# A change to a kernel

A Trainium2 kernel in raw Bass. Each change is traced through the code before it is run; then its result is given, and at the end why.

## The inputs

From the reference program:

~~~python
D_MODEL = 2048
BATCH = 1
SEQ = 256
DEPTH = 1
GRID_W = 64
MIX_WIDTH = D_MODEL
CONV_WIDTH = MIX_WIDTH // 2
NA_HEADS = 16
NA_HEAD_DIM = (MIX_WIDTH - CONV_WIDTH) // NA_HEADS
NA_WIDTH = NA_HEADS * NA_HEAD_DIM
CONV_KERNEL = 31
WIN_ROWS_MAX = 8
WIN_COLS = 16
D_FF = 4 * D_MODEL
IN_COLS = 2 * CONV_WIDTH + 3 * NA_WIDTH
RMS_EPS = 1e-6
LN_EPS = 1e-5
NEG_INF = -1e30
MLA_HEADS = 16
Q_LORA = 512
KV_LORA = 512
QK_NOPE = 128
QK_ROPE = 64
V_HEAD = 128
QK_HEAD = QK_NOPE + QK_ROPE
ROPE_THETA = 10000.0
Q_BLOCK = 128
SGU_WIDTH = D_MODEL
SGU_GROUPS = 8
SGU_GROUP_DIM = SGU_WIDTH // SGU_GROUPS
CHUNK = 128
PEER_HEADS = 8
N_KEYS = 128
N_EXPERTS = N_KEYS * N_KEYS
PEER_TOPK = 16
KEY_DIM = 128
TOKEN_BLOCK = 128
EPS = 1e-6
OFF_CQ = Q_LORA
OFF_CKV = OFF_CQ + KV_LORA
OFF_KPE = OFF_CKV + QK_ROPE
OFF_SGU = OFF_KPE + 2 * SGU_WIDTH
IN_COLS_2 = OFF_SGU + 2 * D_MODEL
_drawn_inputs = setup_inputs
def setup_inputs(seed=0):
    out = dict(first_inputs(seed))
    for name, value in second_inputs(seed + 1).items():
        if name != "x":
            out[name + "_2"] = value
    return out
def setup_inputs(seed=0):
    import zlib
    import numpy as np
    out = dict(_drawn_inputs(seed))
    spreads = {}
    factors = {'b_dw': 3.148,
     'conv_ln_b': 4.581,
     'rpb': 6.706,
     'g_norm1_2': 2.685,
     'g_q_a_2': 8.0,
     'g_kv_a_2': 5.564,
     'sgu_ln_g_2': 5.312,
     'sgu_ln_b_2': 26.381,
     'b_spatial_2': 3.853,
     'b_gate_2': 22.818,
     'g_norm2_2': 8.0}
    for name, (base, spread) in spreads.items():
        noise = np.random.default_rng([zlib.crc32(name.encode()), seed]).standard_normal(out[name].shape)
        drawn = base * np.exp(spread * noise) if base else spread * noise
        out[name] = __import__('jax').numpy.asarray(drawn.astype(out[name].dtype))
    for name, factor in factors.items():
        out[name] = (out[name] * factor).astype(out[name].dtype)
    return out
~~~

## The kernel

This version passes the check below. Parts that the changes do not touch are left out, as marked.

~~~python
from contextlib import ExitStack
import concourse.bass as bass
import numpy as np
from concourse import mybir
F32 = mybir.dt.float32
F32R = mybir.dt.float32r
I32 = mybir.dt.int32
U32 = mybir.dt.uint32
ACT = mybir.ActivationFunctionType
ALU = mybir.AluOpType
AX = mybir.AxisListType
P = 128
T = 256
NH = T // P
D = 2048
DC = D // P
CW = D // 2
CC = CW // P
TAPS = 31
PADT = T + TAPS - 1
HEADS, HD = 16, 64
GRID_W, WR, WC = 64, 8, 16
# ... lines 23 to 26 left out
QK = NOPE + ROPE
LC = LORA // P
GROUPS, GD = 8, 256
PH, NKEYS, TOPK = 8, 128, 16
PICKS = PH * TOPK
RING = 4
KPE_W = 256
GR = 8
NEG = -1e30
C_ID, C_NA, C_CAUSAL, C_TRIL, C_FREQ, C_IOTA = 0, 128, 384, 512, 640, 672
# ... lines 37 to 45 left out
VEC_ROWS = _at
# ... lines 47 to 68 left out
        for instruction in instructions:
# ... lines 70 to 72 left out
class Core:
# ... lines 74 to 77 left out
        self.outs = 0
# ... lines 79 to 82 left out
        self.at = (nc.sbuf_base + 31) // 32 * 32
# ... lines 84 to 93 left out
        self.ps = ctx.enter_context(nc.psum_tensor("ps", [P, 8, 512], F32))
        self.landed = [sem(f"slab_landed{i}") for i in range(RING)]
        self.high_ready = sem("high_ready")
        self.low_ready = sem("low_ready")
        self.slabs_used = sem("slabs_used")
        self.outs_free = sem("outs_free")
        self.factor = self.small[:, 40:42]
        self.ident = self.const[:, C_ID:C_ID + P]
        self.arena = self.at
    def place(self, name, shape, dt=F32, at=None):
        at = self.at if at is None else self.arena + at
        size = 4 * int(np.prod(shape[1:]))
        self.at = at + (size + 31) // 32 * 32
        return self.nc.alloc_sbuf_tensor_at(name, shape, dt, offset=at)
    def scratch(self, at, *buffers):
        self.at = self.arena + at
# ... lines 110 to 112 left out
    def new(self, *names):
        self.stage += 1
        sems = [self.nc.alloc_semaphore(f"{n}_{self.stage}") for n in names]
        self.past += sems
        return sems
# ... lines 118 to 130 left out
    def load_slab(self, sp, dma, tile, i, first=False):
        if not first:
            sp.wait_ge(self.low_ready, (tile - 1) * (2 * RING) + (2 * i + 2))
        src = dma(i)
# ... lines 135 to 149 left out
    def multiply_slab(self, pe, tile, i, out, th, tl, chunk, start, stop, w=512):
        mm = self.nc.tensor.matmul
# ... lines 152 to 163 left out
def tile_view(w, col, width=512):
    rows = w.rearrange("(s c p) n -> s p c n", c=4, p=P)
# ... lines 166 to 180 left out
def dense(core, name, n, source, evacuate, nexts, w=512, dve_slab=None, before=None,
          act_tile=None, dve_tile=None, act_slab=None, pool_part=None, after_slab=None, pe_slab=None, block=None, p0=0):
    nc, base, outs = core.nc, core.tiles, core.outs
    split = core.ahead
    core.ahead = 1 if nexts is not None else 0
# ... lines 186 to 289 left out
def transpose_split(core, src, chunks, hi, lo, sems, scale=None):
# ... lines 291 to 331 left out
def first_norm_stage(core, gain_name, scratch):
    nc, x = core.nc, core.x
    NQ, W = 4, D // 4
    with ExitStack() as local:
        core.local = local
# ... lines 337 to 344 left out
        def _(act):
            for q in range(NQ):
                act_part(act, 4 * q, 4 * q + 4)
                for half in range(NH):
                    n = NQ * half + q
                    nc.scalar.activation(squares[:, (n % 4) * W:(n % 4 + 1) * W], x[:, half, q * W:(q + 1) * W], ACT.Square,
                                         accum_out=parts[:, n:n + 1]).then_inc(x_sums, 1)
# ... lines 352 to 365 left out
def residual_tile_stage(core, block, gained, gained_when, eps, gain_name, junk, nexts=None, evacuate=None, next_w=512):
    nc, base, outs, x = core.nc, core.tiles, core.outs, core.x
    core.ahead = 1
# ... lines 369 to 416 left out
    def _(act):
# ... lines 418 to 421 left out
        def squares(q):
            act.wait_ge(x_ready, 2 * q + 2)
            for half in range(NH):
                if q:
                    act.wait_ge(x_sums, 2 * q - 1 + half)
                nc.scalar.activation(junk[:, half, :], x[:, half, cols(q)], ACT.Square,
                                     accum_out=parts_x[:, 4 * half + q:4 * half + q + 1]).then_inc(x_sums, 1)
# ... lines 429 to 481 left out
def setup_stage(core, ins, first, turned_taps):
    nc = core.nc
    with ExitStack() as local:
        core.local = local
        const_in, rows_in, taps_in, x_in, turned, copied = core.new(
            "const_in", "rows_in", "taps_in", "x_in", "turned", "copied")
        rows, taps = core.scratch(0, ("vec_rows", [VEC_ROWS, P]), ("taps_rows", [TAPS, CW]))
# ... lines 489 to 508 left out
        def _(act):
            for name, n in VECS:
                at = VEC_AT[name]
                src = ins[name][0]
                if len(src.shape) == 1:
                    src = src.rearrange("(c p) -> c p", p=P)
# ... lines 515 to 525 left out
def split_stage(core, src, chunks, hi, lo, scale=None):
    nc = core.nc
    with ExitStack() as local:
        core.local = local
# ... lines 530 to 535 left out
def mlp_stage(core, block, w_up, w_down, gain_row, gains, total, gained, nexts, scratch, junk):
    nc, base, outs = core.nc, core.tiles - 1, core.outs - 1
# ... lines 538 to 541 left out
    done, core.ahead, LAST = RING + core.ahead, 1, QUARTERS - 1
# ... lines 543 to 546 left out
    with ExitStack() as local:
        core.local = local
# ... lines 549 to 593 left out
        def _(act):
# ... lines 595 to 605 left out
            def square(n):
                act.wait_ge(core.outs_free, (LAST * (2 * NT) + outs + NT + n) * 2 + 6)
                for half in range(NH):
                    if n:
                        act.wait_ge(summed, 2 * n - 1 + half)
                    nc.scalar.activation(junk[:, half, :], total[:, half, n * 512:(n + 1) * 512], ACT.Square,
                                         accum_out=parts[:, 4 * half + n:4 * half + n + 1]).then_inc(summed, 1)
# ... lines 613 to 640 left out
        def _(dve):
# ... lines 642 to 654 left out
            def scale(n):
                dve.wait_ge(core.outs_free, (LAST * (2 * NT) + outs + NT + n) * 2 + 6)
# ... lines 657 to 689 left out
def load_biases(sp, rpb, bias, biases_in, n):
    row, k = n // ROWS, n % ROWS
    half, r = row // (P // GRID_W), row % (P // GRID_W)
    src = bass.AP(rpb.tensor, (WR - 1 + k - row) * (2 * WC - 1) + WC - GRID_W,
                  [[1, GRID_W], [(2 * WR - 1) * (2 * WC - 1), HEADS], [1, GRID_W]])
    dst = bias[r * GRID_W:(r + 1) * GRID_W, :, half, k * GRID_W:(k + 1) * GRID_W]
    sp.dma_start(dst, src).then_inc(biases_in[half], 16)
# ... lines 697 to 711 left out
        at = (0 if t < 4 else 2 * CW) + t % 4 * T
# ... lines 713 to 716 left out
def mixing_stage(core, block, w_in, w_out, rpb, gain_row, nexts, b):
    nc, base, outs = core.nc, core.tiles, core.outs
    split, core.ahead = core.ahead, 1
    scale, side = HD ** -0.5, (TAPS - 1) // 2
# ... lines 721 to 770 left out
    def _(pool):
# ... lines 772 to 775 left out
        for half in range(NH):
            pool.wait_ge(biases_in[half], 16 * ROWS * NH)
            for h in range(0, HEADS, 2):
                pool.wait_ge(core.slabs_used, (6 + 4 * half + h // 4) + 3)
# ... lines 780 to 784 left out
    def _(pe):
        mm, turn = nc.tensor.matmul, nc.tensor.transpose
# ... lines 787 to 848 left out
        for s in range(MIX_SLABS):
            t, r = mixing_slab(s)
            if r == 0:
                pe.wait_ge(core.outs_free, (t + outs) * 2 + 2)
# ... lines 853 to 870 left out
    def _(act):
        def read_out(t):
            act.wait_ge(*used(t))
            for half in range(NH):
                f = core.factor[:, half:half + 1]
                if t < 4:
                    if t >= 2:
                        act.wait_ge(gated_turned, t - 1)
                    nc.scalar.activation(b.raw[:, t % 2, half, T:], bank(t, half)[:, T:], ACT.Sigmoid,
                                         scale=f).then_inc(gates_ready, 1)
                elif t < 8:
# ... lines 882 to 885 left out
                    nc.scalar.activation(b.raw[:, t % 2, half, :], bank(t, half), ACT.Copy, scale=f).then_inc(core.outs_free, 1)
                else:
                    nc.scalar.activation(b.v[:, half, (t - 8) * 512:(t - 7) * 512], bank(t, half), ACT.Copy,
                                         scale=f).then_inc(core.outs_free, 1)
# ... lines 890 to 893 left out
        def lay_heads(u):
            act.wait_ge(qk_turned, u + 1)
            nc.scalar.copy(b.qk[:, u, :, :], core.ps[:, 4, :].rearrange("p (c t) -> p c t", c=2)).then_inc(qk_laid, 1)
        def lay_probs(h):
            act.wait_ge(probs_turned, h + 1)
            nc.scalar.copy(b.bias[:, h, :, :], core.ps[:, 6, :].rearrange("p (k t) -> p k t", k=2)).then_inc(probs_laid, 1)
        def exponents(h):
            act.wait_ge(peaked, h + 1)
            for half in range(NH):
                nc.scalar.activation(b.s[:, h % 2, half, :], b.s[:, h % 2, half, :], ACT.Exp,
                                     bias=b.peak[:, h % 2, half:half + 1],
                                     accum_out=b.total[:, h, half:half + 1]).then_inc(exps, 1)
# ... lines 906 to 914 left out
        def conv_high(g):
            act.wait_ge(silu, g + 1)
            nc.scalar.copy(chunks(core.th, g), chunks(b.conv, g)).then_inc(c_high, 1)
        def attended_high(g):
            act.wait_ge(mixed, g + 1)
            nc.scalar.copy(core.th[:, CC + 2 * g:CC + 2 * g + 2, :], mix_bank(g)).then_inc(a_high, 1)
# ... lines 921 to 925 left out
        def sums(t):
            act.wait_ge(*used(t))
            if t > IN_TILES:
                act.wait_ge(core.outs_free, (t + outs) * 2 + 4)
            square(t, 1).then_inc(summed, 1)
            act.wait_ge(scaled, t - IN_TILES + 1)
            square(t, 0).then_inc(core.outs_free, 1)
# ... lines 933 to 965 left out
    def _(dve):
        tt = nc.vector.tensor_tensor
        def gate(t):
            for half in range(NH):
                dve.wait_ge(gates_ready, 2 * t + half + 1)
                o = b.raw[:, t % 2, half, T:]
                nc.vector.scalar_tensor_tensor(out=o, in0=bank(t, half)[:, 0:T], scalar=core.factor[:, half:half + 1], in1=o,
                                               op0=ALU.mult, op1=ALU.mult).then_inc(core.outs_free, 1)
# ... lines 974 to 988 left out
        def mask_and_peak(h):
# ... lines 990 to 997 left out
            nc.vector.scalar_tensor_tensor(out=o, in0=i, scalar=scale, in1=m, op0=ALU.mult, op1=ALU.add).then_inc(masked, 1)
# ... lines 999 to 1043 left out
        def branch_scale(t):
# ... lines 1045 to 1049 left out
            tt(b.mix[:, 1, cols(t)], bank(t, 1), b.gains[:, cols(t)], ALU.mult).then_inc(core.outs_free, 1)
# ... lines 1051 to 1094 left out
def latent_hooks(core, lat, ch, cl, kr, cos, sin, positions, junk, few):
# ... lines 1096 to 1102 left out
    outs = core.outs
# ... lines 1104 to 1120 left out
    def by_scalar(act, slab):
        if slab < 2:
            act.wait_ge(core.outs_free, outs * 2 + 4)
            for j in (2 * slab, 2 * slab + 1):
                nc.scalar.activation(squares[:, j, :], latent(j), ACT.Square, accum_out=ms[:, j:j + 1]).then_inc(sums, 1)
# ... lines 1126 to 1128 left out
        if 7 <= slab < 11:
            for c in (2 * slab - 14, 2 * slab - 13):
                act.wait_ge(turned, c + 1)
                nc.scalar.activation(ch[:, c, :], bank(c), ACT.Copy, scale=core.v("g_q_a_2", c)).then_inc(high, 1)
# ... lines 1133 to 1136 left out
        if slab == 15:
            act.wait_ge(kr_turned, 1)
            nc.scalar.copy(kr[0:ROPE, :], core.ps[0:ROPE, 4, 0:T]).then_inc(kr_read, 1)
# ... lines 1140 to 1205 left out
def latent_dense(core, source, ch, cl, q, kv, nexts):
    nc, base, outs = core.nc, core.tiles, core.outs
    split, core.ahead = core.ahead, 1
    with nc.Block() as block:
# ... lines 1210 to 1219 left out
        def _(pe):
            for part in range(2):
                with pe.Fori(0, 2) as u:
                    for i in range(RING):
                        tile = u + (base + 2 * part)
                        pe.wait_ge(core.outs_free, u * 8 + (outs + 8 * part + i) * 2 + 2)
                        core.multiply_slab(pe, tile, i, 2 * (i % 2), ch, cl, LC * part, True, True, width(8 * part))
        @block.scalar
        def _(act):
            def read_out(s):
                act.wait_ge(core.slabs_used, base * RING + s + 3)
                w = width(s)
                o = q[:, :, s * w:(s + 1) * w] if s < 8 else kv[:, :, (s - 8) * w:(s - 7) * w]
                for half in range(NH):
                    nc.scalar.copy(o[:, half], core.ps[:, 2 * (s % 2) + half, 0:w]).then_inc(core.outs_free, 1)
# ... lines 1235 to 1248 left out
def sgu_hooks(core, u, v, w, g_rows, b_rows, w_in, g_in, b_in, scratch):
    nc = core.nc
    outs = core.outs
# ... lines 1252 to 1254 left out
    wt, junk = core.scratch(scratch, ("w_spatial_t", [P, GROUPS, P]), ("junk", [P, D]))
# ... lines 1256 to 1277 left out
    def by_scalar(act, slab):
        if slab == 0:
            act.wait_ge(core.outs_free, outs * 2 + 4)
            nc.scalar.activation(junk[:], v[:, 0, :], ACT.Identity, accum_out=mean[:, 0:1]).then_inc(sums, 1)
        if slab in (2, 3):
            act.wait_ge(sums, slab - 1)
            act.wait_ge(centred, slab - 1)
            nc.scalar.activation(junk[:], v[:, slab - 2, :], ACT.Square, accum_out=ms[:, slab - 2:slab - 1]).then_inc(sums, 1)
# ... lines 1286 to 1288 left out
    def mix(dve, g):
        dve.wait_ge(mixed, g + 1)
        dve.wait_ge(core.outs_free, (g // 2 + outs) * 2 + 6)
# ... lines 1292 to 1296 left out
    def by_vector(dve, slab, step=[]):
# ... lines 1298 to 1300 left out
        if slab == 0:
            dve.wait_ge(core.outs_free, outs * 2 + 4)
# ... lines 1303 to 1339 left out
def gates_and_heads_stage(core, source, b_gate, q, kv, kr, cos, sin, masks, ob, nexts, scratch, few):
    nc, base, outs = core.nc, core.tiles, core.outs
    split, core.ahead = core.ahead, 1
# ... lines 1343 to 1345 left out
    scale = QK ** -0.5
    width = 3 * P
    spans = ((0, P), (P, T))
    with ExitStack() as local:
        core.local = local
# ... lines 1351 to 1366 left out
        def _(sp):
            def load_b(t):
                if t >= 2:
                    sp.wait_ge(core.outs_free, (t - 2 + outs) * 2 + 6)
# ... lines 1371 to 1381 left out
        def _(pe):
            mm = nc.tensor.matmul
# ... lines 1384 to 1418 left out
            for slab in range(slabs):
                t, i = slab // RING, slab % RING
                if i == 0:
                    pe.wait_ge(core.outs_free, (t + outs) * 2 + 2)
# ... lines 1423 to 1430 left out
        def _(act):
            def step(k):
                act.wait_ge(stepped, k + 1)
                if k < HEADS:
                    nc.scalar.copy(qk_t[:], core.ps[:, 4, :]).then_inc(qk_copied, 1)
                h = k - 2
                if 0 <= h < HEADS:
                    nc.scalar.copy(pt[:], core.ps[:, 6, 0:width]).then_inc(probs_copied, 1)
                h = k - 1
                if 0 <= h < HEADS:
                    act.wait_ge(peaked, h + 1)
                    for half, (at, m) in enumerate(spans):
                        nc.scalar.activation(s[:, at:at + m], s[:, at:at + m], ACT.Exp, bias=peak[:, half:half + 1],
                                             accum_out=total[:, h, half:half + 1]).then_inc(exps, 1)
                h = k - 3
                if 0 <= h < HEADS:
                    act.wait_ge(inverted, h + 1)
                    act.wait_ge(qr_copied, min(k + 1, HEADS))
                    for half in range(NH):
                        nc.scalar.activation(key(h, half), core.ps[:, 7, half * VH:(half + 1) * VH], ACT.Copy,
                                             scale=inverse[:, h, half:half + 1]).then_inc(normed, 1)
            def open_gates(t):
                act.wait_ge(core.outs_free, (t + outs) * 2 + 6)
# ... lines 1454 to 1468 left out
        def _(dve):
# ... lines 1470 to 1476 left out
            def step(k):
# ... lines 1478 to 1481 left out
                if 0 <= h < HEADS:
                    dve.wait_ge(exps, 2 * h)
                    dve.wait_ge(masks_made, 3)
                    nc.vector.scalar_tensor_tensor(out=s[:], in0=core.ps[:, 5, 0:width], scalar=scale, in1=masks,
                                                   op0=ALU.mult, op1=ALU.add).then_inc(masked, 1)
                    dve.wait_ge(masked, h + 1)
                    for half, (at, m) in enumerate(spans):
# ... lines 1489 to 1494 left out
            def read_out(t):
                dve.wait_ge(b_in[t % 2], t // 2 * 16 + 16)
                dve.wait_ge(core.slabs_used, (t + base) * RING + (RING + 2))
# ... lines 1498 to 1501 left out
                for half in range(NH):
                    nc.vector.scalar_tensor_tensor(out=g[:, half, :], in0=core.ps[:, 2 * (t % 2) + half, :],
                                                   scalar=core.factor[:, half:half + 1], in1=pieces[:, t % 2],
                                                   op0=ALU.mult, op1=ALU.add).then_inc(core.outs_free, 1)
# ... lines 1506 to 1533 left out
    core.outs += n
def best_keys(core, dve, step, u, sub, b):
    half, h, v = u // PH, u % PH, core.nc.vector
# ... lines 1537 to 1541 left out
    step.all(*[v.max_index(b.best_at[:, s, 8:16], b.best[:, s, 8:16], b.rest[:, s, :]) for s in range(2)],
             v.tensor_tensor(b.cand[:].rearrange("p (a b) -> p a b", a=TOPK),
                             b.best[:, 0, :].unsqueeze(2).broadcast_to([P, TOPK, TOPK]),
                             b.best[:, 1, :].unsqueeze(1).broadcast_to([P, TOPK, TOPK]), ALU.add))
# ... lines 1546 to 1555 left out
def experts_of_pairs(core, dve, step, u, sub, b):
    v, wide = core.nc.vector, [P, TOPK, TOPK]
    hot = core.const[:, C_IOTA:C_IOTA + TOPK].unsqueeze(1).broadcast_to(wide)
# ... lines 1559 to 1562 left out
    where = slice(u * TOPK, (u + 1) * TOPK)
    step.all(*[v.tensor_reduce(b.keys_of[:, s, where], b.one_hot[:, s], AX.X, ALU.add) for s in range(2)])
    step.all(v.scalar_tensor_tensor(out=b.expert_f[:], in0=b.keys_of[:, 0, where], scalar=float(NKEYS),
                                    in1=b.keys_of[:, 1, where], op0=ALU.mult, op1=ALU.add))
    v.tensor_copy(b.index[:, where], b.expert_f[:]).then_inc(b.picked, 1)
class Named:
# ... lines 1569 to 1575 stand in the diff
    ).then_inc(p.landed[n % GR], 16)
def out_and_queries_stage(core, block, w_out, w_queries, gain_rows, keys_in_dram, x_home, peer_u, p):
    nc, base, outs = core.nc, core.tiles, core.outs
    split, core.ahead = core.ahead, 0
    x, W = core.x, 512
    ms, tmp, parts = core.small[:, 0:2], core.small[:, 4:6], core.small[:, 16:24]
    def gain(c):
        return core.v("g_norm2_2", c)
    def source(t):
        return tile_view(w_out, t * W) if t < 4 else tile_view(w_queries, (t - 4) * W)
    with ExitStack() as local:
        core.local = local
        (gains_in, keys_in, x_kept, x_turned, x_high, x_low, x_sums, mean_ready, rooted, factored, keys_turned,
# ... lines 1589 to 1595 stand in the diff
        def cols(q):
            return slice(q * W, (q + 1) * W)
        def bank(c):
            return core.ps[:, 4 + c % 4, 0:T]
        @block.sync
        def _(sp):
            sp.dma_start(p.gains[:], gain_rows.partition_broadcast(P)).then_inc(gains_in, 16)
            for t in range(1, 8):
                for i in range(RING):
                    core.load_slab(sp, source(t), base + t, i)
                if t == 4:
                    sp.wait_ge(core.slabs_used, (base + 4) * RING + 2)
                    sp.dma_start(p.keys[:], keys_in_dram).then_inc(keys_in, 16)
                if t == 5:
                    sp.wait_ge(core.outs_free, (3 + outs) * 2 + 6)
                    sp.dma_start(x_home.rearrange("(h p) d -> p h d", p=P), x[:]).then_inc(x_kept, 16)
        @block.tensor
        def _(pe):
            def turn_x(q):
                pe.wait_ge(core.outs_free, (q + outs) * 2 + 6)
                for c in range(4 * q, 4 * q + 4):
                    if q:
                        pe.wait_ge(x_low, c - 3)
                    for half in range(NH):
                        last = nc.tensor.transpose(bank(c)[:, half * P:(half + 1) * P], x[:, half, c * P:(c + 1) * P],
                                                   core.ident)
                    last.then_inc(x_turned, 1)
            def turn_keys():
                pe.wait_ge(keys_in, 16)
                for b in range(4):
                    pe.wait_ge(x_low, DC - 3 + b)
                    for j in range(4):
                        last = nc.tensor.transpose(core.ps[:, 4 + b, j * P:(j + 1) * P], p.keys[:, 4 * b + j, :], core.ident)
                    last.then_inc(keys_turned, 1)
            def query_slab(t, i):
                for k in range(4):
                    if k % 2 == 0:
                        pe.wait_ge(core.low_ready, (base + t) * (2 * RING) + (2 * i + k // 2 + 1))
# ... lines 1634 to 1640 left out
                last.then_inc(core.slabs_used, 1)
            def score(t):
                pe.wait_ge(core.outs_free, (4 + t + outs) * 2 + 6)
                pe.wait_ge(keys_copied, t + 1)
                if t:
                    pe.wait_ge(scores_out, 2 * t)
# ... lines 1647 to 1654 left out
            for s in range(8 * RING):
                t, i = s // RING, s % RING
                if i == 0:
                    pe.wait_ge(core.outs_free, (t + outs) * 2 + 2)
# ... lines 1659 to 1672 left out
        def _(act):
            def high(q):
                for c in range(4 * q, 4 * q + 4):
                    act.wait_ge(x_turned, c + 1)
                    nc.scalar.activation(p.th[:, c, :], bank(c), ACT.Copy, scale=gain(c)).then_inc(x_high, 1)
            def squares(q):
                act.wait_ge(core.outs_free, (q + outs) * 2 + 6)
                for half in range(NH):
                    n = NH * q + half
                    nc.scalar.activation(p.squares[:, n % 2, :], x[:, half, cols(q)], ACT.Square,
                                         accum_out=parts[:, 4 * half + q:4 * half + q + 1]).then_inc(x_sums, 1)
                    if n:
                        act.wait_ge(x_sums, n)
            def copy_keys():
                for b in range(4):
                    act.wait_ge(keys_turned, b + 1)
                    nc.scalar.copy(p.keys_t[:, 4 * b:4 * b + 4, :],
                                   core.ps[:, 4 + b, :].rearrange("p (j n) -> p j n", j=4)).then_inc(keys_copied, 1)
            def read_out(t):
                act.wait_ge(core.slabs_used, (t + 4 + base) * RING + (RING + 2))
                if t >= 2:
                    act.wait_ge(scored, 2 * (t - 1))
                for b in range(2):
                    nc.scalar.copy(p.queries_t[:, t % 2, 2 * b:2 * b + 2, :], core.ps[:, 2 * (t % 2) + b, :].rearrange(
                        "p (c t) -> p c t", c=2)).then_inc(core.outs_free, 1)
            def copy_scores(t):
                act.wait_ge(factored, 6)
                for half in range(NH):
                    act.wait_ge(scored, 2 * t + half + 1)
                    nc.scalar.activation(p.sub[:, half, 4 * t:4 * t + 4, :],
                                         core.ps[:, 4 + half, :].rearrange("p (j n) -> p j n", j=4), ACT.Copy,
                                         scale=core.factor[:, half:half + 1]).then_inc(scores_out, 1)
# ... lines 1705 to 1718 left out
                if s in (21, 25, 29):
                    read_out((s - 21) // 4)
                if s in (22, 26, 30):
                    copy_scores((s - 22) // 4)
            read_out(3)
# ... lines 1724 to 1732 stand in the diff
            step, pick_step = Steps(dve, factored), Steps(dve, steps)
            def add(q):
                dve.wait_ge(core.slabs_used, (q + base) * RING + (RING + 2))
                nc.vector.tensor_tensor(x[:, :, cols(q)], core.ps[:, 2 * (q % 2):2 * (q % 2) + 2, :], x[:, :, cols(q)],
                                        ALU.add).then_inc(core.outs_free, 2)
# ... lines 1738 to 1743 left out
            def norm_h2(half):
                dve.wait_ge(gains_in, 16)
                nc.vector.scalar_tensor_tensor(out=p.h2[:, half, :], in0=x[:, half, :],
                                               scalar=core.factor[:, half:half + 1], in1=p.gains[:],
                                               op0=ALU.mult, op1=ALU.mult).then_inc(h2_ready, 1)
            def pick(unit, part):
                dve.wait_ge(scores_out, 2 * (unit // 2) + 1)
# ... lines 1751 to 1774 left out
    core.outs += 8
def peer_stage(core, block, p, peer_u, peer_v, counts, gain, out):
    nc = core.nc
    UNITS, KB, SLOTS, HALF = NH * PH, 1024, 6, D // 2
    v_rows = peer_v.rearrange("(a b) d -> a b d", a=NKEYS)
    v_pieces = peer_v.rearrange("e (c n) -> (e c) n", c=2)
    with ExitStack() as local:
# ... lines 1782 to 1797 stand in the diff
        col_hot = place("col_hot", [P, 8, NKEYS], at=84 * KB)
        turned_keys = place("turned_keys", [P, 2, P], at=90 * KB)
        turned_w = place("turned_weight", [P, P], at=91 * KB)[:]
        slabs = place("expert_slabs", [P, SLOTS, HALF], at=-112 * KB)
        summed = place("x_and_pieces", [P, NH, HALF], at=-88 * KB)
        pieces = place("expert_pieces", [P, GR, HALF], at=-80 * KB)
        piece_at = (core.const[:, C_TRIL:C_TRIL + PICKS].bitcast(U32), place("piece_index", [P, PICKS], U32, at=92 * KB)[:])
        piece_f = (core.const[:, C_TRIL:C_TRIL + PICKS], place("piece_number", [P, PICKS], at=92 * KB)[:])
        gains = place("g_final_rows", [P, D], at=-32 * KB)
        result = place("result", [P, NH, D], at=-24 * KB)
        iota = core.const[:, C_NA:C_NA + NKEYS]
        weight = core.const[:, C_NA + NKEYS:C_NA + NKEYS + NH * PICKS]
        left = place("x_left", [P, NH, HALF], at=-48 * KB)
        ms, rf, tmp, sums_of = core.small[:, 0:2], core.small[:, 2:4], core.small[:, 4:6], core.small[:, 16:24]
        rows_out = out.rearrange("(h p) d -> p h d", p=P)
# ... lines 1813 to 1818 stand in the diff
            for m in range(SLOTS):
                sp.wait_ge(freed, NH * PICKS + m // 2 + 1)
                sp.dma_start(slabs[:, m], v_rows[:, m, 0:HALF]).then_inc(slab_in[m], 16)
            sp.wait_ge(freed, NH * PICKS + 4)
            sp.wait_ge(p.x_kept, 16)
            sp.dma_start(summed[:], rows_out[:, :, HALF:D]).then_inc(sums_in, 16)
            for m in range(SLOTS, NKEYS):
                sp.wait_ge(slab_used, m - SLOTS + 1)
# ... lines 1827 to 1830 left out
            for half in range(NH):
                for part in range(2):
                    at = slice(part * D // 2, (part + 1) * D // 2)
                    sp.wait_ge(normed, 2 * half + part + 1)
                    sp.dma_start(rows_out[:, half, at], result[:, half, at]).then_inc(stored, 16)
            sp.wait_ge(stored, 16 * 2 * NH)
        @block.gpsimd
        def _(pool):
# ... lines 1839 to 1845 stand in the diff
            for n in range(UNITS * TOPK):
                if n >= GR:
                    pool.wait_ge(piece_used, n - GR + 1)
                nc.gpsimd.indirect_dma_start(
                    pieces[:, n % GR, :], None, v_pieces,
                    bass.IndirectOffsetOnAxis(ap=piece_at[n % NH][:, n // NH:n // NH + 1], axis=0)
                ).then_inc(piece_landed[n % GR], 16)
        @block.vector
        def _(dve):
            step, final_step = Steps(dve, done), Steps(dve, final)
            wide = p.total[:].unsqueeze(2).broadcast_to([P, PH, TOPK])
            def tops(half):
                return p.top[:, half * PH:(half + 1) * PH, :]
# ... lines 1859 to 1866 left out
            def weigh(half):
                dve.wait_ge(gelued, half + 1)
                w = weight[:, half_of(half)].rearrange("p (g k) -> p g k", k=TOPK)
# ... lines 1870 to 1880 left out
            def index_pieces():
# ... lines 1882 to 1884 left out
                for half in range(NH):
                    nc.vector.tensor_scalar(piece_at[half], piece_f[half], 2.0, 1.0, ALU.mult, ALU.add).then_inc(
                        pieces_indexed, 1)
            nc.vector.memset(core.small[:, 60:61], 0.0).then_inc(freed, GR)
            nc.vector.memset(core.small[:, 61:62], 0.0).then_inc(hot_used, 8)
# ... lines 1890 to 1914 stand in the diff
            dve.wait_ge(columns, 4)
            def add_piece(n):
                dve.wait_ge(piece_landed[n % GR], n // GR * 16 + 16)
                if n >= NH:
                    dve.wait_ge(piece_used, n - NH + 1)
                half, c = n % NH, n % NH * PICKS + n // NH
                nc.vector.scalar_tensor_tensor(out=summed[:, half, :], in0=pieces[:, n % GR, :], scalar=weight[:, c:c + 1],
# ... lines 1922 to 1929 left out
            for n in range(P // 8, NH * PICKS):
                add_piece(n)
            dve.wait_ge(x_back, 16)
            for half in range(NH):
                dve.wait_ge(slab_used, NKEYS + half)
# ... lines 1935 to 1951 left out
        def _(pe):
            mm = nc.tensor.matmul
            def turn(half):
                pe.wait_ge(p.picked, (half + 1) * PH)
                if half:
                    pe.wait_ge(columns, 2)
                for n in range(2):
                    last = nc.tensor.transpose(core.ps[:, 6, n * P:(n + 1) * P], p.keys_of[:, n, half_of(half)], core.ident)
                last.then_inc(turned, 1)
                pe.wait_ge(weighted, half + 1)
                nc.tensor.transpose(core.ps[:, 6, 2 * P:3 * P], weight[:, half_of(half)], core.ident).then_inc(turned, 1)
            def spread(g, half, i):
# ... lines 1964 to 1968 left out
                mm(core.ps[:, 4 + i // 4, i % 4 * P:(i % 4 + 1) * P], row_hot[:, i, :], col_hot[:, i, :],
                   start=True, stop=True).then_inc(hot_used, 1)
            def slab(m):
                pe.wait_ge(slab_in[m % SLOTS], m // SLOTS * 16 + 16)
                for half in range(NH):
                    for q in range(2):
                        end = mm(core.ps[:, 2 * half + q, :], by_expert[:, half, m, :], slabs[:, m % SLOTS, q * 512:(q + 1) * 512],
# ... lines 1976 to 1981 stand in the diff
                    spread(g, 0, i)
            turn(1)
            for r in range(P // 8):
                for i in range(8):
                    spread(r, 1, i)
# ... lines 1987 to 1990 left out
        def _(act):
            def hot_by_scalar(count, half, t, at, which):
                act.wait_ge(hot_used, t + (half * P + at + 4))
                for w in which:
                    for i in range(4):
                        n = at + i
                        nc.scalar.activation((row_hot, col_hot)[w][:, n % 8, :], iota, ACT.Abs, scale=-1.0,
                                             bias=turned_keys[:, w, bass.ds(t + n, 1)]).then_inc(distant, 1)
                act.wait_ge(distant, count)
                for w in which:
                    hot = (row_hot, col_hot)[w][:, at % 8:at % 8 + 4, :]
                    nc.scalar.activation(hot, hot, ACT.Relu, scale=-1.0, bias=1.0).then_inc(
                        (rows_one, cols_hot[at % 8 // 4])[w], 4)
                if 0 in which:
                    act.wait_ge(rows_one, t + (half * P + at + 4))
                    for i in range(4):
                        n = at + i
                        nc.scalar.activation(row_hot[:, n % 8, :], row_hot[:, n % 8, :], ACT.Copy,
                                             scale=turned_w[:, bass.ds(t + n, 1)]).then_inc(rows_hot, 1)
            def read_out(g, half, bank):
                act.wait_ge(hot_used, g * 8 + (half * P + bank * 4 + 12))
                nc.scalar.copy(by_expert[:, half, :, bass.ds(g * 8 + bank * 4, 4)],
                               core.ps[:, 4 + bank, :].rearrange("p (t k) -> p k t", t=4)).then_inc(read, 1)
            def exponentiate(half):
                act.wait_ge(shifted, half + 1)
                mine = p.top[:, half * PH:(half + 1) * PH, :]
                nc.scalar.activation(mine, mine, ACT.Exp).then_inc(exped, 1)
            def gelu(half):
                act.wait_ge(freed, (half + 1) * PICKS + GR)
                mine = weight[:, half_of(half)]
                nc.scalar.activation(mine, mine, ACT.Gelu_apprx_tanh).then_inc(gelued, 1)
            def copy_keys(half):
                act.wait_ge(turned, 2 * half + 1)
                nc.scalar.copy(turned_keys[:], core.ps[:, 6, 0:2 * P].rearrange("p (s t) -> p s t", s=2)).then_inc(columns, 1)
# ... lines 2025 to 2031 stand in the diff
            act.wait_ge(p.x_kept, 16)
            act.wait_ge(iota_in, 16)
            act.wait_ge(columns, 2)
            both = (0, 1)
            for k in range(2):
# ... lines 2037 to 2043 left out
            exponentiate(1)
# ... lines 2045 to 2051 left out
            act.wait_ge(freed, NH * PICKS + GR)
# ... lines 2053 to 2057 left out
            nc.scalar.activation(core.small[:, 60:61], core.ident[:, 0:1], ACT.Sqrt).then_inc(distant, 1)
            act.wait_ge(slab_used, 80)
            for half in range(NH):
                act.wait_ge(piece_used, NH * PICKS - NH + half + 1)
                nc.scalar.activation(result[:, half, HALF:D], summed[:, half, :], ACT.Square,
                                     accum_out=sums_of[:, 4 * half + 2:4 * half + 3]).then_inc(sums, 1)
            for n in range(2 * NH):
# ... lines 2065 to 2067 left out
                nc.scalar.activation(result[:, half, c], left[:, half, c], ACT.Square,
                                     accum_out=sums_of[:, 4 * half + q:4 * half + q + 1]).then_inc(sums, 1)
# ... lines 2070 to 2072 left out
def build(nc, ins, out):
    with ExitStack() as ctx:
        core = Core(nc, ctx)
        KB = 1024
        place = core.place
# ... lines 2078 to 2099 left out
        m.junk = junk = place("square_junk", [P, NH, 512], at=80 * KB)
        setup_stage(core, ins, lambda i: mixing_source(w_in, w_out, i), m.wdw_t)
        first_norm_stage(core, "pre_mix_g", 16 * KB)
        def scale_to(dst, func=ACT.Copy):
            def evacuate(act, t, half, psum):
                return nc.scalar.activation(dst[:, half, bass.ds(t * 512, psum.shape[-1])], psum, func,
                                            scale=core.factor[:, half:half + 1])
# ... lines 2107 to 2110 left out
        residual_tile_stage(core, block, m.mix, (when,), 1e-6, "pre_mlp_g", junk)
# ... lines 2112 to 2114 left out
        when = mlp_stage(core, block, w_up, w_down, ins["post_mlp_g"][0], mlp_gain, total, mlp, tile_view(w_in2, 0), 0, junk)
        KPE, Z0 = 2 * LORA, 2 * LORA + ROPE
        lat = place("latents", [P, NH, 2 * LORA + ROPE], at=64 * KB)
        residual_tile_stage(core, block, mlp, when, 1e-6, "g_norm1_2", junk, tile_view(w_in2, LORA),
# ... lines 2119 to 2121 left out
        dense(core, "shared_key", 1, None, lambda act, t, half, psum: nc.scalar.activation(
            lat[:, half, KPE:], psum[:, 0:ROPE], ACT.Copy, scale=core.factor[:, half:half + 1]),
# ... lines 2124 to 2130 left out
        sgu_in = core.new("w_spatial_in", "ln_g_in", "ln_b_in")
# ... lines 2132 to 2163 left out
        split_stage(core, z_u, DC, core.th, core.tl)
        p = Named()
        p.th = place("x_turned_high", [P, DC, T], F32R, at=0)
        p.tl = place("x_turned_low", [P, DC, T], F32R, at=16 * KB)
        p.keys = place("keys", [P, 2 * PH, P], at=-32 * KB)
        p.keys_t = place("keys_turned", [P, 2 * PH, P], at=-24 * KB)
        p.queries_t = place("peer_queries_turned", [P, 2, 4, T], at=-8 * KB)
        p.rows = place("expert_rows", [P, GR, D], at=-112 * KB)
# ... lines 2172 to 2181 left out
        p.h2 = place("h2", [P, NH, D], at=64 * KB)
# ... lines 2183 to 2194 left out
def kernel(**inputs):
# ... lines 2196 to 2201 left out
    for name in _INS:
# ... lines 2203 to 2207 left out
        ins[name] = nc.dram_tensor(f"in_{name}", a.shape, _mybir.dt.from_np(a.dtype), kind="ExternalInput").ap()
    arrays["shape_constants"] = shape_constants()
    ins["shape_constants"] = nc.dram_tensor("shape_constants", (P, C_ALL), F32, kind="ExternalInput").ap()
# ... lines 2211 to 2216 left out
~~~

## The check

Each version is built for the chip and then run in the instruction-level simulator with its race detector on. The run must end, and the outputs must be finite and agree with the reference within bounds. A version can fail by a data race, a semaphore race, a deadlock, NaN or inf, wrong values, a read of memory that it has not written, or a refusal by the build. The simulator fills memory that was never written with NaN and refuses most reads of bytes that still belong to an earlier tile.

## Change 1, to the kernel above

~~~diff
--- before.py
+++ after.py
@@ -1569,7 +1569,10 @@
     pass
 PICK_PARTS = (best_keys, best_pairs, experts_of_pairs)
 EARLY_UNITS = 4
-PICK_DOTS = 232
+PICK_DOTS = 150
+LATE_DOT = 232
+PE_ROWS = tuple(range(4, 120, 6))
+PE_LAG = 7
 def gather_row(nc, p, n, peer_u):
     nc.gpsimd.indirect_dma_start(
         p.rows[:, n % GR, :], None, peer_u, bass.IndirectOffsetOnAxis(ap=p.index[:, n:n + 1], axis=0)
@@ -1589,7 +1592,7 @@
          keys_copied, scored, scores_out, h2_ready, steps) = core.new(
             "gains_in", "keys_in", "x_kept", "x_turned", "x_high", "x_low", "x_sums", "mean_ready", "rooted",
             "factor_steps", "keys_turned", "keys_copied", "scored", "scores_out", "h2_ready", "pick_steps")
-        p.x_kept = x_kept
+        p.x_kept, p.h2_ready = x_kept, h2_ready
         p.picked, = core.new("unit_picked")
         p.landed = core.new(*[f"row_landed{i}" for i in range(GR)])
         p.scores_out = scores_out
@@ -1724,9 +1727,12 @@
             copy_scores(3)
         @block.gpsimd
         def _(pool):
-            pool.wait_ge(core.slabs_used, (base + 8) * RING + 2)
             pool.wait_ge(p.picked, 1)
             for n in range(GR):
+                if n < RING:
+                    pool.wait_ge(core.low_ready, (base + 7) * (2 * RING) + (2 * n + 2))
+                else:
+                    pool.wait_ge(core.slabs_used, (base + 7) * RING + (RING + 1 + n % 2))
                 gather_row(nc, p, n, peer_u)
         @block.vector
         def _(dve):
@@ -1782,16 +1788,19 @@
         core.local = local
         (done, freed, shifted, exped, gelued, weighted, turned, columns, rows_hot, rows_one, hot_used, distant, read,
          iota_in, sums_in, x_back, gain_in, added, sums, mean_ready, rooted, normed, stored, final, piece_used,
-         pieces_indexed, slab_used) = core.new(
+         pieces_indexed, slab_used, quarters_turned, quarters_laid, rows_dotted) = core.new(
             "dve_done", "rows_used", "shifted", "exponentiated", "gelued", "weighted", "picks_turned",
             "columns_copied", "rows_hot", "rows_one", "hot_used", "distant", "spread_read", "iota_in",
             "sums_in", "x_back", "gain_in", "x_added", "x_sums", "mean_ready", "rooted", "normed",
-            "stored", "final_steps", "pieces_used", "pieces_indexed", "expert_slabs_used")
+            "stored", "final_steps", "pieces_used", "pieces_indexed", "expert_slabs_used",
+            "row_quarters_turned", "row_quarters_laid", "rows_dotted")
         cols_hot = core.new("cols_hot_low", "cols_hot_high")
         slab_in = core.new(*[f"expert_slab_in{i}" for i in range(SLOTS)])
         piece_landed = core.new(*[f"piece_landed{i}" for i in range(GR)])
         landed, rows = p.landed, p.rows
         place = core.place
+        h2_turned = place("h2_turned", [P, DC, P], at=0)
+        row_turned = place("row_turned", [P, DC, P], at=8 * KB)
         by_expert = place("by_expert", [P, NH, NKEYS, P], at=-48 * KB)
         junk = place("junk", [P, 2, D], at=16 * KB)
         row_hot = place("row_hot", [P, 8, NKEYS], at=80 * KB)
@@ -1813,6 +1822,13 @@
         both_sides = (left, summed)
         def half_of(half):
             return slice(half * PICKS, (half + 1) * PICKS)
+        by_order = []
+        for n in range(UNITS * TOPK):
+            by_order += [n] * (n not in PE_ROWS) + [n - PE_LAG] * (n - PE_LAG in PE_ROWS)
+        def row_read(n):
+            if n in PE_ROWS:
+                return quarters_turned, 4 * (PE_ROWS.index(n) + 2)
+            return freed, GR + by_order.index(n) + 1
         @block.sync
         def _(sp):
             sp.dma_start(iota, counts).then_inc(iota_in, 16)
@@ -1839,7 +1855,7 @@
             for n in range(GR, UNITS * TOPK):
                 if n % TOPK == 0:
                     pool.wait_ge(p.picked, n // TOPK + 1)
-                pool.wait_ge(freed, n + 1)
+                pool.wait_ge(*row_read(n - GR))
                 gather_row(nc, p, n, peer_u)
             pool.wait_ge(freed, NH * PICKS + GR)
             pool.wait_ge(pieces_indexed, NH)
@@ -1890,25 +1906,38 @@
             nc.vector.memset(core.small[:, 62:63], 0.0).then_inc(read, 2)
             dve.wait_ge(p.scores_out, 2 * 4)
             parts_left = 3 * (UNITS - EARLY_UNITS)
+            def dot(n):
+                dve.wait_ge(landed[n % GR], n // GR * 16 + 16)
+                k = by_order.index(n)
+                if k:
+                    dve.wait_ge(freed, k + GR - 1)
+                nc.vector.tensor_tensor_reduce(out=junk[:, k % 2, :], in0=rows[:, n % GR, :], in1=p.h2[:, n // PICKS, :],
+                                               scale=1.0, scalar=0.0, op0=ALU.mult, op1=ALU.add,
+                                               accum_out=weight[:, n:n + 1]).then_inc(freed, 1)
+            def diagonal(n):
+                i, k = PE_ROWS.index(n), by_order.index(n)
+                dve.wait_ge(rows_dotted, i + 1)
+                dve.wait_ge(freed, k + GR - 1)
+                nc.vector.tensor_tensor_reduce(out=junk[:, k % 2, 0:P], in0=core.ps[:, 7, i % 2 * P:(i % 2 + 1) * P],
+                                               in1=core.ident, scale=1.0, scalar=0.0, op0=ALU.mult, op1=ALU.add,
+                                               accum_out=weight[:, n:n + 1]).then_inc(freed, 1)
             for u in range(UNITS):
                 for j in range(TOPK):
                     n = u * TOPK + j
-                    dve.wait_ge(landed[n % GR], n // GR * 16 + 16)
-                    if n:
-                        dve.wait_ge(freed, n + GR - 1)
-                    nc.vector.tensor_tensor_reduce(out=junk[:, n % 2, :], in0=rows[:, n % GR, :], in1=p.h2[:, u // PH, :],
-                                                   scale=1.0, scalar=0.0, op0=ALU.mult, op1=ALU.add,
-                                                   accum_out=weight[:, n:n + 1]).then_inc(freed, 1)
+                    if n not in PE_ROWS:
+                        dot(n)
+                    if n - PE_LAG in PE_ROWS:
+                        diagonal(n - PE_LAG)
                     k = n * parts_left // PICK_DOTS
                     if k < (n + 1) * parts_left // PICK_DOTS and k < parts_left:
                         PICK_PARTS[k % 3](core, dve, step, EARLY_UNITS + k // 3, p.sub, p)
-                    if n in (4 * TOPK + 6, PICK_DOTS + 1):
+                    if n in (4 * TOPK + 6, LATE_DOT + 1):
                         shift(u // PH)
                     if n in (5 * TOPK + 6, 15 * TOPK + 6):
                         share(u // PH)
                     if j == 2 and u == PH:
                         weigh(0)
-                    if n == PICK_DOTS + 4:
+                    if n == LATE_DOT + 4:
                         index_pieces()
             weigh(1)
             dve.wait_ge(iota_in, 16)
@@ -1976,6 +2005,29 @@
                                  start=m == 0, stop=m == NKEYS - 1)
                     if half == NH - 1 or m == NKEYS - 1:
                         end.then_inc(slab_used, 1)
+            def turn_row(src, banks_read):
+                if banks_read:
+                    pe.wait_ge(quarters_laid, banks_read)
+                for c in range(DC):
+                    last = nc.tensor.transpose(core.ps[:, c // 4, c % 4 * P:(c % 4 + 1) * P], src[:, c * P:(c + 1) * P], core.ident)
+                    if c % 4 == 3:
+                        last.then_inc(quarters_turned, 1)
+            def dot_by_tensor(i, n):
+                pe.wait_ge(landed[n % GR], n // GR * 16 + 16)
+                turn_row(rows[:, n % GR, :], 4 * i + 4)
+                if i >= 2:
+                    pe.wait_ge(freed, GR + by_order.index(PE_ROWS[i - 2]) + 1)
+                for c in range(DC):
+                    if c % 4 == 0:
+                        pe.wait_ge(quarters_laid, 4 * (i + 1) + c // 4 + 1)
+                    last = mm(core.ps[:, 7, i % 2 * P:(i % 2 + 1) * P], row_turned[:, c, :], h2_turned[:, c, :],
+                              start=c == 0, stop=c == DC - 1)
+                last.then_inc(rows_dotted, 1)
+            pe.wait_ge(core.outs_free, (core.outs - 1) * 2 + 6)
+            pe.wait_ge(p.h2_ready, 1)
+            turn_row(p.h2[:, 0, :], 0)
+            for i, n in enumerate(PE_ROWS):
+                dot_by_tensor(i, n)
             turn(0)
             with pe.Fori(0, P // 8) as g:
                 for i in range(8):
@@ -2025,7 +2077,18 @@
             def copy_weight(half):
                 act.wait_ge(turned, 2 * half + 2)
                 nc.scalar.copy(turned_w, core.ps[:, 6, 2 * P:3 * P]).then_inc(columns, 1)
-            exponentiate(0)
+            def lay_row(dst, i):
+                for q in range(4):
+                    act.wait_ge(quarters_turned, 4 * i + q + 1)
+                    if i >= 2 and q == 0:
+                        act.wait_ge(rows_dotted, i - 1)
+                    nc.scalar.copy(dst[:, 4 * q:4 * q + 4, :], core.ps[:, q, :].rearrange("p (c t) -> p c t", c=4)).then_inc(
+                        quarters_laid, 1)
+            lay_row(h2_turned, 0)
+            for i, n in enumerate(PE_ROWS):
+                lay_row(row_turned, i + 1)
+                if n == 4 * TOPK + 6:
+                    exponentiate(0)
             copy_keys(0)
             gelu(0)
             copy_weight(0)
~~~

### Trace

1. Hunks in order.
   - Constants: `PICK_DOTS` 232→150, `LATE_DOT = 232`, `PE_ROWS` = 4, 10, …, 118 (20 rows), `PE_LAG = 7`.
   - `p.h2_ready` is exported.
   - The first eight gathers wait separately on `low_ready` or `slabs_used`.
   - Three semaphores are added, plus `h2_turned` (arena 0–8 KiB) and `row_turned` (8–16 KiB).
   - `by_order` and `row_read` are added, and the Pool wait for slot reuse changes.
   - DVE gains `dot` and `diagonal` (bank 7).
   - PE gains `turn_row` (banks 0–3) and `dot_by_tensor` (bank 7).
   - ACT gains `lay_row`, and `exponentiate(0)` moves.

2. Early gathers. `p.rows` begins at -112 KiB, 8 KiB per slot. Row n<4 waits `low_ready >= (base+7)*8 + 2n+2`. `load_slab` for a tile waits `(tile-1)*8 + 2i+2` before refilling slab i, so this is the release of raw slab n of the last tile (t = 7).
   Rows 4..7 wait `slabs_used` +5, +6, +5, +6. `read_out` uses `RING+2` for a whole tile, so slab i is done at +i+3: +5 is slab 2, +6 is slab 3, the last users of buffers 0 and 1 of a two-deep pair. That fits a layout of four raw slabs, two high and two low. The placement lines are left out, so the fit is by count only.

3. `by_order`. At n=11 it appends 11 then 4; at n=125, 125 then 118. No PE row is lost, and the list has 256 entries. After n=127 its first 128 entries are exactly rows 0..127, so `gelu(0)` waiting `freed >= 136` covers every half-0 weight, diagonals included. From 128 on, index equals row, so the slab load's `freed >= 256 + m//2 + 1` still names slot m//2's last row.

4. Slot reuse. Gather 12 waits `row_read(4)` = `quarters_turned >= 8`: h2 gives 4 and row 4 gives 4. The last, row 118 (index 19), needs 84 = 4*21. A non-PE row waits `GR + index + 1`, and the initial memset supplies GR. Counts agree. The increment sits on each quarter's last transpose, and matmuls complete in order, so the slot has been read.

5. `junk` on DVE. Position k waits `freed >= k+7`, meaning k-1 entries are complete, so the user of `junk[:, k%2]` two positions earlier is done. `diagonal` uses the same k counter. Its in0 is PSUM and in1 is the SBUF identity: one PSUM input, legal as the Trainium skill's PSUM page states.

6. PE/ACT handshake. The h2 transposes fill banks 0–3 after `outs_free >= (core.outs-1)*2+6`, the complete read-out of the previous stage's tile 7, and after `h2_ready >= 1`, half 0 of `p.h2`.
   Row i=0 waits `quarters_laid >= 4` before reusing those banks; its matmuls wait 5, 6, 7, 8. For i=19 the values are 80, then 81..84. ACT's total is 4 + 80 = 84. `lay_row(row_turned, i+1)` waits `rows_dotted >= i`, so the matmuls of row i-1 have read `row_turned`. At i=0 there is no previous reader. This closes.

7. The arithmetic. `row_turned[:, c, :]` holds [d, token], as does `h2_turned`; out[t, t'] sums row_t·h2_t' over 16 chunks. Multiplying by the identity and summing the free axis leaves the diagonal, into `weight[:, n]`, the old column. Rows 4..118 are all below PICKS, so half 0 of h2 is correct. Operands are F32, as in the existing `row_hot` matmuls.

8. Are bytes 0–16 KiB live? `p.th` lies there. Its last PE readers, the query matmuls, precede the h2 transposes in PE order, and ACT's first write waits on those. `by_expert` spans -48..80 KiB, half 0 ending at 16 KiB; ACT writes half 0 only after `copy_weight(0)`, after every dot by PE. The old schedule ran picks up to n=231 while half 0 of `by_expert` was being filled from about n=130, so pick buffers could not have lain there. `junk` starts at 16 KiB.

9. Deadlock? ACT lays row 70 (70 = 4+66, in `PE_ROWS`), then `exponentiate(0)` waits `shifted`. DVE reaches `shift(0)` at n=70 after diagonal 58 (at n=65), which depends only on work before ACT's row 70. `share(0)` at n=86 then has `exped`.
   PE at row i waits for diagonal i-2, issued at PE_ROWS[i-1]+1, before row PE_ROWS[i] on DVE. Diagonal i is issued at PE_ROWS[i]+7 and needs only rows up to there; for the reuse of its slot, gather n+8 needs just PE's transposes of row n. At n=130 `weigh(0)` waits `gelued`, which needs `turn(0)` on PE, behind row 118; its diagonal came at n=125. No cycle.

10. Picks. 36 parts over 150 dots: part k comes near n = 150(k+1)/36. Unit 4 is done near n=12, before gather 64. The last half-0 part, k=11, falls at n=49, before `shift(0)` at 70. The last part, k=35, is at n=149, before 233. `shift(1)` and `index_pieces` keep positions 233 and 236 through `LATE_DOT`.

11. Bank 7. Row i writes half i%2 after diagonal i-2 has been read, so no byte is shared without order. Does `start=True` harm the other half? Only bits are cleared, not data, and group i-1 is complete.
    But diagonal i-1 on DVE reads bank 7 while PE may write the other half for row i: diagonal 4 is issued at n=11, and row 10's matmuls wait on landing and laid quarters, not on diagonal 4. Nothing orders that pair. The skill's PSUM page says TensorE writing and VectorE reading one bank and quadrant at once collide, even in disjoint columns.

12. Likelihood of that overlap. Row n_i is gathered once row n_i-8 is read, so if DVE sets the pace PE finishes row i several rows before diagonal i-1, issued at n_i+1. If the gathers set the pace, row n_i lands only shortly before and the two can coincide. This is an unordered bank share, not a byte race; whether it is flagged depends on detector granularity and timing.

13. Weighing. Counts, layouts, liveness and progress close. The riskiest new access by bytes is ACT writing `row_turned` over PE's operand, closed by `act.wait_ge(rows_dotted, i - 1)`. The one open place is bank 7's two halves, which would be a bank conflict (B). The forecast is a pass, with that reservation.

Verdict before the run: it passes the check (chance of passing: 64 in 100).

### Result

The version failed with a data race.

~~~text
PsumBankConflict: PSUM bank conflict (core 0): DVE READ(ps) and the earlier PE WRITE(ps) both use PSUM bank 7, partitions 0-31, and nothing orders them: the earlier instruction is PE instruction #8691 and engine DVE is only synchronized with PE instructions through #8659.
Prior Instruction I-19425 :  PE Matmult out=[dt.float32@ps_set+3712:[[4096, 128], [1, 128]]] in=[dt.float32@h2_turned_14705_set+1920:[[2048, 128], [1, 128]], dt.float32@row_turned_14706_set+1920:[[2048, 128], [1, 128]]] start_tensor_calc=False stop_tensor_calc=True tile_size=(128, 128) tile_position=(0, 0)  update:S[rows_dotted_18]++1
Current Instruction I-17088 : DVE TENSOR_TENSOR_REDUCE wait:S[rows_used_18]>=17 out=[dt.float32@junk_14708_set:[[4096, 128], [1, 128]], dt.float32@const_49_set+260:[[688, 128], [1, 1]]] in=[dt.float32@ps_set+3584:[[4096, 128], [1, 128]], dt.float32@const_49_set:[[688, 128], [1, 128]], 0, 1] isa_opcode=174 verify=True op_name=TENSOR_TENSOR_REDUCE rd1_en=True subdim=0 shape=CustomDveShape.TTSS imm2=0.0 row=1 perf_max=0 stateful=False 
~~~

## Trying a fix

Step 11 found this. DVE's `rows_used_18>=17` is k=10, so `diagonal(4)`, reading ps+3584; PE's ps+3712 is row 10, chunk 15. Repair: order every diagonal before the next row's matmuls. Waiting for diagonal i-1 in `dot_by_tensor` does this without another bank.

~~~diff
--- before.py
+++ after.py
@@ -2016,6 +2016,6 @@
                 pe.wait_ge(landed[n % GR], n // GR * 16 + 16)
                 turn_row(rows[:, n % GR, :], 4 * i + 4)
-                if i >= 2:
-                    pe.wait_ge(freed, GR + by_order.index(PE_ROWS[i - 2]) + 1)
+                if i:
+                    pe.wait_ge(freed, GR + by_order.index(PE_ROWS[i - 1]) + 1)
                 for c in range(DC):
                     if c % 4 == 0:
~~~

Row 10 now waits `freed >= 19`, the completion of diagonal 4 at index 10; diagonals already wait `rows_dotted`, so bank 7 alternates strictly. The new risk is deadlock. Diagonal i-1 is issued at PE_ROWS[i]+1 and needs only row i-1's matmuls; row i's transposes precede the wait, and diagonal i comes six positions later. Progress therefore holds. A second fault elsewhere, hidden until now, remains possible, but a pass is likely. Chance of passing: 84 in 100.

The patched version passed the check.

The run confirms that `i - 1` closes the conflict in bank 7 without a deadlock; the patched version was not run on a chip. It cures the fault. It gives up the overlap of row i's matmuls with diagonal i-1, so the two halves no longer serve as a double buffer. The forecast's "needs only row i-1's matmuls" is false: diagonal i-1 also waits `freed, k + GR - 1`, so the DVE dots before it count too.

## Why change 1 failed

The rule comes from the PSUM page of the Trainium skill: two engines on one bank and quadrant must be ordered, even in disjoint columns. Before the change every row's dot product ran on DVE from SBUF operands, so these lines had no PE write and DVE read in one bank to order.

A run on the chip could go wrong: where the accesses coincide, the page gives `PSUM_COLLISION` and wrong reads. Chip behaviour was not run.

The trace in hindsight. Step 11 reached the very pair reported, and its "Nothing orders that pair" held.

Step 12 then went wrong. It turned a missing order into a question of pace: "whether it is flagged depends on detector granularity and timing". The granularity had already been settled by the page cited in step 11, bank × quadrant, and step 13 itself says that the two halves "would be a bank conflict (B)". Pace orders nothing; a wait does. Even if PE finished row 10 early, DVE held no wait that showed it.

Step 13 compounded this by setting an open fault aside "with that reservation". The printed `rows_dotted, i + 1` and `if i >= 2` were enough before the run.

To carry over. When a change double-buffers matmul results in two column halves of one PSUM bank, on the same partitions, while another engine reads the other half, look for a wait, or a chain of waits, that orders each read against the neighbouring row's writes. Without one, count it as a bank conflict, however the timing seems likely to fall. Halves in different 32-partition quadrants would not conflict.
